# A change to a kernel

A Trainium2 kernel in raw Bass. Each change is traced through the code before it is run; then its result is given, and at the end why.

## The inputs

From the reference program:

~~~python
D_MODEL = 1024
BATCH = 1
SEQ = 512
DEPTH = 2
N_MEM = 256
N_MIXERS = 2
N_GLA = (DEPTH + 1) // 2
N_CONV = DEPTH // 2
GLA_HEADS = 4
GLA_DK = 128
GLA_DV = 256
GLA_QK = GLA_HEADS * GLA_DK
GLA_V = GLA_HEADS * GLA_DV
GLA_GATE_RANK = 16
GLA_GATE_NORM = 16.0
GLA_CHUNK = 64
CONV_CH = D_MODEL
CONV_WIDTH = 31
MEM_HEADS = 4
MEM_DH = 128
MEM_W = MEM_HEADS * MEM_DH
D_FF = 2816
ALPHA = (2 * DEPTH) ** 0.25
BETA = (8 * DEPTH) ** -0.25
LN_EPS = 1e-5
RMS_EPS = 1e-6
GLA_IN = 2 * GLA_QK + 2 * GLA_V + GLA_GATE_RANK + MEM_W
GLA_OUT_IN = GLA_V + MEM_W
CONV_IN = 2 * CONV_CH + MEM_W
CONV_OUT_IN = CONV_CH + MEM_W
kernel_name = "hybrid_gla_conformer_deepnorm_memory"
_drawn_inputs = setup_inputs
def setup_inputs(seed: int = 0) -> dict:
    key = jax.random.key(seed)
    ks = jax.random.split(key, 20)
    nrm = lambda k, shape, s: jax.random.normal(k, shape, jnp.float32) * s
    return {
        "x": nrm(ks[0], (BATCH, SEQ, D_MODEL), 1.0),
        "mem": nrm(ks[1], (BATCH, N_MEM, D_MODEL), 1.0),
        "ln_g": 1.0 + nrm(ks[2], (DEPTH, 3, D_MODEL), 0.01),
        "ln_b": nrm(ks[3], (DEPTH, 3, D_MODEL), 0.01),
        "ffn1_w_gu": nrm(ks[4], (DEPTH, D_MODEL, 2 * D_FF), D_MODEL ** -0.5),
        "ffn1_w_down": nrm(ks[5], (DEPTH, D_FF, D_MODEL), BETA * D_FF ** -0.5),
        "ffn2_w_gu": nrm(ks[6], (DEPTH, D_MODEL, 2 * D_FF), D_MODEL ** -0.5),
        "ffn2_w_down": nrm(ks[7], (DEPTH, D_FF, D_MODEL), BETA * D_FF ** -0.5),
        "mem_w_kv": nrm(ks[8], (DEPTH, D_MODEL, 2 * MEM_W), D_MODEL ** -0.5),
        "gla_w_in": nrm(ks[9], (N_GLA, D_MODEL, GLA_IN), D_MODEL ** -0.5),
        "gla_w_gate2": nrm(ks[10], (N_GLA, GLA_GATE_RANK, GLA_QK), GLA_GATE_RANK ** -0.5),
        "gla_b_gate": nrm(ks[11], (N_GLA, GLA_QK), 0.01),
        "gla_g_onorm": 1.0 + nrm(ks[12], (N_GLA, GLA_DV), 0.01),
        "gla_w_out": nrm(ks[13], (N_GLA, GLA_OUT_IN, D_MODEL), BETA * GLA_OUT_IN ** -0.5),
        "conv_w_in": nrm(ks[14], (N_CONV, D_MODEL, CONV_IN), D_MODEL ** -0.5),
        "conv_w_dw": nrm(ks[15], (N_CONV, CONV_WIDTH, CONV_CH), CONV_WIDTH ** -0.5),
        "conv_b_dw": nrm(ks[16], (N_CONV, CONV_CH), 0.01),
        "conv_ln_g": 1.0 + nrm(ks[17], (N_CONV, CONV_CH), 0.01),
        "conv_ln_b": nrm(ks[18], (N_CONV, CONV_CH), 0.01),
        "conv_w_out": nrm(ks[19], (N_CONV, CONV_OUT_IN, D_MODEL), BETA * CONV_OUT_IN ** -0.5),
    }
def setup_inputs(seed=0):
    import zlib
    import numpy as np
    out = dict(_drawn_inputs(seed))
    spreads = {}
    factors = {'gla_w_gate2': 3.108,
     'gla_b_gate': 24.252,
     'gla_g_onorm': 55.629,
     'conv_b_dw': 8.0,
     'conv_ln_g': 53.668,
     'conv_ln_b': 54.165,
     'mem': 3.328,
     'mem_w_kv': 3.24}
    for name, (base, spread) in spreads.items():
        noise = np.random.default_rng([zlib.crc32(name.encode()), seed]).standard_normal(out[name].shape)
        drawn = base * np.exp(spread * noise) if base else spread * noise
        out[name] = __import__('jax').numpy.asarray(drawn.astype(out[name].dtype))
    for name, factor in factors.items():
        out[name] = (out[name] * factor).astype(out[name].dtype)
    return out
~~~

## The kernel

This version passes the check below. Parts that the changes do not touch are left out, as marked.

~~~python
from contextlib import ExitStack
import concourse.bass as bass
from concourse import mybir
ALU = mybir.AluOpType
ACT = mybir.ActivationFunctionType
F32 = mybir.dt.float32
F32R = mybir.dt.float32r
I32 = mybir.dt.int32
AX_X = mybir.AxisListType.X
P = 128
SEQ = 512
D = 1024
DK = D // P
# ... lines 14 to 18 left out
HEADS = 4
# ... lines 20 to 24 left out
PAD = WIDTH - 1
# ... lines 26 to 42 left out
FFN_N = [8, 70, 108, 168]
GLA_N, GLA_OUT_N = 46, 62
CONV_N, CONV_OUT_N = 146, 160
DIAG_N = CONV_N + 10
N_CHUNKS = 206
DOWN_K = [4, 4, 7, 7]
# ... lines 49 to 58 left out
PLAIN = 2
# ... lines 60 to 67 left out
UNIT = [0, 2, 4, 6, 8, 9, 11]
# ... lines 69 to 97 left out
def build(nc, a, out):
# ... lines 99 to 101 left out
    with ExitStack() as ctx:
        def sem(name):
            return ctx.enter_context(nc.semaphore(name))
# ... lines 105 to 114 left out
        tiny = sb("tiny", [P, 72])
# ... lines 116 to 118 left out
        ones = sb("ones", [P, P])
# ... lines 120 to 127 left out
        raw = sb("raw", [P, 2, 8, 256])
        whi = sb("whi", [P, 2, 8, 256], F32R)
        wlo = sb("wlo", [P, 2, 8, 256], F32R)
# ... lines 131 to 169 left out
        _, _, b_hi_c, _, b_lo_c = views(("conv_in3", [P, DK, PAD + SEQ], F32), ("align_c3", [P, SEQ - DK * PAD % SEQ], F32),
# ... lines 171 to 194 left out
        T_SUM = [(x11, x12, x11), (x12, x12, x22), (x22, x22, x11), (x21, x21, x22)]
# ... lines 196 to 200 left out
        rows_loaded, first_loaded, consts, gate_w_loaded = (
            sem(n) for n in ("rows_loaded", "first_loaded", "consts", "gate_w_loaded"))
        x_loaded = [sem("x_loaded0"), sem("x_loaded1")]
        mem_loaded = [sem("mem_loaded0"), sem("mem_loaded1")]
        raw_loaded = [sem("raw_loaded0"), sem("raw_loaded1")]
        hi_ready, lo_ready, w_used = sem("hi_ready"), sem("lo_ready"), sem("w_used")
        tr_done, tr_evac = sem("tr_done"), sem("tr_evac")
        mem_hi_ready, mem_ready = sem("mem_hi_ready"), sem("mem_ready")
        kv_evac, kv_stored, kv_loaded, first_hi, first_lo = (
            sem(n) for n in ("kv_evac", "kv_stored", "kv_loaded", "first_hi", "first_lo"))
        silu_done, mul_done, h_hi_done, h_done = (
            sem(n) for n in ("silu_done", "mul_done", "h_hi_done", "h_done"))
        y_even, y_evac, res_done, u0_ready, u_acc, q_acc, sq_done = (
            sem(n) for n in ("y_even", "y_evac", "res_done", "u0_ready", "u_acc", "q_acc", "sq_done"))
        shift_mm, shift_ready, stats_mm, stat_step, var_ready, rs_ready, rstd_diag, mean_mm, rstd_mm = (
            sem(n) for n in ("shift_mm", "shift_ready", "stats_mm", "stat_step", "var_ready",
                             "rs_ready", "rstd_diag", "mean_mm", "rstd_mm"))
        y_half, u_half, sq_half, q_half = (sem(n) for n in ("y_half", "u_half", "sq_half", "q_half"))
        centred, normed, affine_done, x_hi_ready, x_ready = (
            sem(n) for n in ("centred", "normed", "affine_done", "x_hi_ready", "x_ready"))
        gla_evac, z_mm, gate_act, gate_in, gate_chain, exps, prods = (
            sem(n) for n in ("gla_evac", "z_mm", "gate_act", "gate_in", "gate_chain",
                             "exps", "prods"))
        scores_mm, max_done, neg_max_done, p_exp, inv_done, p_norm, pt_mm, pt_evac, mo_mm, mo_hi_done, mo_done = (
            sem(n) for n in ("scores_mm", "max_done", "neg_max_done", "p_exp", "inv_done", "p_norm",
                             "pt_mm", "pt_evac", "mo_mm", "mo_hi_done", "mo_done"))
        kdt_mm, kdt_evac, att_mm, att_evac, ds_mm, state_done, o_mm, o_read, ss_done = (
            sem(n) for n in ("kdt_mm", "kdt_evac", "att_mm", "att_evac", "ds_mm", "state_done",
                             "o_mm", "o_read", "ss_done"))
        reset_done, att_clear, tap_init = sem("reset_done"), sem("att_clear"), sem("tap_init")
        rms_mm, rms_var, rms_rs, rms_diag, rms_bcast, y_scaled, y_ready, y_hi_done, y_done, gla_masks = (
            sem(n) for n in ("rms_mm", "rms_var", "rms_rs", "rms_diag", "rms_bcast", "y_scaled",
                             "y_ready", "y_hi_done", "y_done", "gla_masks"))
        diag_built, diag_stored = sem("diag_built"), sem("diag_stored")
        diag_loaded = [sem("diag_loaded0"), sem("diag_loaded1")]
        early_loaded, early_hi_done, early_done, early_stored = (
            sem(n) for n in ("early_loaded", "early_hi_done", "early_done", "early_stored"))
        conv_lo_loaded = [sem("conv_lo_loaded0"), sem("conv_lo_loaded1")]
        w_sum, ex_hi_ready, ex_lo_ready, part_mm, part_done, t_sum, t_hi_ready, t_ready = (
            sem(n) for n in ("w_sum", "ex_hi_ready", "ex_lo_ready", "part_mm", "part_done", "t_sum", "t_hi_ready", "t_ready"))
        conv_evac, glu_done, taps_done, conv_pad, tap_split, cin_hi_done, cin_done = (
# ... lines 242 to 248 stand in the diff
            def load(n, s, src, free=None):
                if not isinstance(n, int) or n >= 2:
                    if free is None:
                        sp.wait_ge(lo_ready, n - 1)
                    else:
                        sp.wait_ge(hi_ready, free)
                sp.dma_start(raw[:, s, 0:src.shape[1], 0:src.shape[2]], src).then_inc(raw_loaded[s], 16)
            def cols(w, c0, width=256):
                return w[:, :, bass.ds(c0, width)]
            def ffn(f):
# ... lines 259 to 261 left out
                n0 = FFN_N[f]
# ... lines 263 to 269 left out
                else:
# ... lines 271 to 279 left out
                    if f < 3:
# ... lines 281 to 283 left out
                        sp.wait_ge(x_ready, x_base((LN_GLA_OUT, LN_FFN[1])[f - 1]) + DK)
# ... lines 285 to 294 left out
                def down_loads(p, cs):
                    for c in cs:
                        k, kc = sum(DOWN_K[:c]), DOWN_K[c]
# ... lines 298 to 305 left out
            def diagonals(g):
                kc = TAPS_K[g]
                sp.wait_ge(w_used, DIAG_N + g - 1)
                for half, to in enumerate((whi, wlo)):
# ... lines 310 to 334 left out
            mem = a["mem"][0].rearrange("(b p) d -> p b d", p=P)
            w0 = a["mem_w_kv"][0].rearrange("(k p) n -> p k n", p=P)
            for i in range(2):
                half = slice(4 * i, 4 * i + 4)
# ... lines 339 to 345 stand in the diff
                    i = n - 5
                    sp.dma_start(xin[:, :, i * 512:(i + 1) * 512], x_rows[:, :, i * 512:(i + 1) * 512]).then_inc(x_loaded[i], 16)
            load_parameters()
            ffn(0)
# ... lines 350 to 355 left out
            sp.wait_ge(x_ready, x_base(LN_FFN[0]) + DK)
# ... lines 357 to 366 left out
            def conv_load(j, free=None):
# ... lines 368 to 370 left out
                if free is None:
                    sp.wait_ge(lo_ready, n + j - 1)
                else:
                    sp.wait_ge(hi_ready, free)
                c = CONV_BLOCK[j]
                for g in range(2):
                    sp.dma_start(raw[:, j % 2, :, g * P:(g + 1) * P],
                                 cols(w, g * D + c * P, P)).then_inc(raw_loaded[j % 2], 16)
            for j in range(4):
                conv_load(j)
            sp.wait_ge(x_ready, x_base(LN_FFN[2]) + DK)
# ... lines 382 to 384 left out
            for j in range(3, 10):
                sp.wait_ge(w_used, n + j - 1)
                for g in range(2):
                    col = 2 * D + 256 * (j - 4) + P * g if CONV_BLOCK[j] is None else g * D + CONV_BLOCK[j] * P
                    sp.dma_start(wlo[:, j % 2, :, g * P:(g + 1) * P].bitcast(F32),
# ... lines 390 to 399 left out
            for name, tiles in (("ln_g", gain), ("ln_b", offset)):
                for j in range(2):
                    row = a[name][DEPTH - 1, 2, 512 * j:512 * j + 512]
                    sp.dma_start(tiles[j], row.partition_broadcast(P)).then_inc(gain_loaded, 16)
# ... lines 404 to 413 left out
        def _(pool):
            def split_lo(n, s, kc=8, width=256, after_dve=False):
                pool.wait_ge(hi_ready, n + 1)
                if after_dve:
                    pool.wait_ge(lo_ready, n)
                nc.gpsimd.tensor_tensor(wlo[:, s, 0:kc, 0:width], raw[:, s, 0:kc, 0:width],
                                        whi[:, s, 0:kc, 0:width].bitcast(F32), ALU.subtract).then_inc(lo_ready, 1)
            def spare_lo_parts(ln, n0):
                to = a_spare(ln)
                for i in range(2):
                    pool.wait_ge(hi_ready, n0 + 4 + i + 1)
                    pool.wait_ge(lo_ready, n0 + 4 + i)
                    nc.gpsimd.tensor_tensor(to[:, 1, A_K * i:A_K * i + A_K, :], raw[:, i, 0:A_K, :],
                                            to[:, 0, A_K * i:A_K * i + A_K, :].bitcast(F32), ALU.subtract).then_inc(lo_ready, 1)
            def lo_of(base, ks, tok, lo, hi):
                for k in ks:
                    pool.wait_ge(x_hi_ready, base + k + 1)
                    if base:
                        pool.wait_ge(affine_done, base - DK + k + 1)
                    nc.gpsimd.tensor_tensor(lo[:, k, tok], u[:, k, tok], hi[:, k, tok].bitcast(F32),
                                            ALU.subtract).then_inc(x_ready, 1)
            def rsqrt(ln, h):
                part = slice(blocks(ln, h)[0], blocks(ln, h)[-1] + 1)
                pool.wait_ge(var_ready, UNIT[ln] + h + 1)
                nc.gpsimd.tensor_tensor(rs[:, part], var[:, part], minus_half[:, part], ALU.pow).then_inc(rs_ready, 1)
# ... lines 439 to 443 left out
            def weight_sums(f, i, s):
                q = summed(f, i, s)
                pool.wait_ge(raw_loaded[s], 16 * (FFN_N[f] // 2 + (3 if f == 3 else 1) + i))
# ... lines 447 to 463 left out
            nc.gpsimd.memset(ones[:, :], 1.0).then_inc(consts, 1)
            nc.gpsimd.memset(ident[:, :], 0.0).then_inc(consts, 1)
            pool.wait_ge(consts, 2)
            nc.gpsimd.affine_select(out=ident[:, :], in_=ident[:, :], compare_op=ALU.not_equal, fill=1.0,
                                    base=0, pattern=[[-1, P]], channel_multiplier=1).then_inc(consts, 1)
# ... lines 469 to 471 left out
            nc.gpsimd.tensor_tensor(w_tap_lo[:, :], w_dw[:, PE_C * WIDTH:(PE_C + 2) * WIDTH], w_tap_hi[:, :].bitcast(F32),
                                    ALU.subtract).then_inc(tap_split, 1)
# ... lines 474 to 485 left out
            for i in range(PLAIN):
                diagonal(i)
            pool.wait_ge(t_ready, 4)
            for i in range(PLAIN, FK // 2):
# ... lines 490 to 497 left out
            nc.gpsimd.affine_select(out=m, in_=m, compare_op=ALU.is_ge, fill=0.0, base=0,
# ... lines 499 to 501 left out
            for s in range(2):
                pool.wait_ge(hi_ready, GLA_N + 2 + s + 1)
                pool.wait_ge(lo_ready, GLA_N + 2 + s)
                nc.gpsimd.tensor_tensor(whi[:, s, 0:4, RANK:2 * RANK], raw[:, s, 0:4, 0:RANK],
                                        whi[:, s, 0:4, 0:RANK].bitcast(F32), ALU.subtract).then_inc(lo_ready, 1)
            split_lo(GLA_N + 5, 1, after_dve=True)
            with pool.Fori(1, 5) as i:
                split_lo(GLA_N + 4 + 2 * i, 0)
                split_lo(GLA_N + 5 + 2 * i, 1)
            split_lo(GLA_N + 14, 0)
            split_lo(GLA_N + 15, 1)
            pool.wait_ge(rms_var, 1)
            nc.gpsimd.tensor_tensor(rms_r, rms_v, minus_half, ALU.pow).then_inc(rms_rs, 1)
            split_lo(GLA_OUT_N, 0, A_K)
            split_lo(GLA_OUT_N + 1, 1, A_K)
            split_lo(GLA_OUT_N + 3, 1, B_K, after_dve=True)
            spare_lo_parts(LN_GLA_OUT, GLA_OUT_N)
            split_lo(GLA_OUT_N + 7, 1, B_K, after_dve=True)
            norm(LN_GLA_OUT)
            all_weight_sums(1)
            norm(LN_FFN[1])
            all_weight_sums(2)
            norm(LN_FFN[2])
            nc.gpsimd.memset(conv_in[:, :, 0:PAD], 0.0).then_inc(conv_pad, 1)
# ... lines 526 to 532 stand in the diff
            split_lo(CONV_OUT_N + 7, 1, B_K, after_dve=True)
            norm(LN_CONV_OUT)
            all_weight_sums(3)
            rsqrt(LN_FFN[3], 0)
            rsqrt(LN_FFN[3], 1)
        @block.scalar
        def _(act):
            def split_hi(turn, s, kc=8, width=256, late=False, used=None):
                n = 2 * turn + s
                if isinstance(n, int) and n >= N_CHUNKS:
                    return
                if not isinstance(n, int) or n >= 2:
                    act.wait_ge(w_used, n - 1 if used is None else used)
                loads = turn + 1 if not isinstance(turn, int) or n < DIAG_N else turn + 3
                if late:
                    loads = turn + 3
                elif isinstance(n, int) and CONV_N <= n < DIAG_N:
                    loads += sum(c is not None for c in CONV_BLOCK[s:n - CONV_N + 1:2])
                act.wait_ge(raw_loaded[s], 16 * loads)
                nc.scalar.copy(whi[:, s, 0:kc, 0:width], raw[:, s, 0:kc, 0:width]).then_inc(hi_ready, 1)
            def extra_hi(f, i, s):
                q = summed(f, i, s)
                act.wait_ge(w_sum, 4 * q + 4)
                nc.scalar.copy(ex_hi[s][:, 2], s4).then_inc(ex_hi_ready, 1)
                nc.scalar.copy(ex_hi[s][:, 0:2], s12[s][:, :, :, :]).then_inc(ex_hi_ready, 1)
            def next_hi(f, i, s):
                last = isinstance(i, int) and i == FK // 2 - 1
                if not isinstance(i, int) or PLAIN <= i + 1 < FK // 2:
                    act.wait_ge(w_sum, 4 * summed(f, i + 1, s) + 4)
                split_hi(FFN_N[f] // 2 + i + 1, s, DOWN_K[s] if last else 8, late=f == 3)
            def h_hi_parts(f, ks):
                for k in ks:
                    nc.scalar.copy(h_hi[:, k, :], hid[:, k, :]).then_inc(h_hi_done, 1)
            def ffn_pair(f, i):
                by_sums = not isinstance(i, int) or i >= PLAIN
                sums_next = not isinstance(i, int) or PLAIN <= i + 1 < FK // 2
                act.wait_ge(w_used, FFN_N[f] + 2 * i + 1)
# ... lines 570 to 572 left out
                if by_sums:
                    for n, b in enumerate((0, 3, 2, 1)):
                        tok = slice(n % 2 * HALF, n % 2 * HALF + HALF)
                        nc.scalar.activation(act_out[n // 2][:, tok], bank[b][:, tok], ACT.Silu).then_inc(silu_done, 1)
                else:
                    for t in range(2):
                        nc.scalar.activation(act_out[t], bank[t][:, :], ACT.Silu).then_inc(silu_done, 1)
# ... lines 580 to 584 left out
                act.wait_ge(w_used, FFN_N[f] + 2 * i + 2)
# ... lines 586 to 588 left out
                if isinstance(i, int) and i == 0:
                    if f == 0:
                        act.wait_ge(kv_stored, 64)
                    for j, (to, _, _) in enumerate(T_SUM):
                        act.wait_ge(t_sum, 4 * f + j + 1)
                        nc.scalar.copy(t_hi[:, j], to).then_inc(t_hi_ready, 1)
                if f in (1, 2) and (not isinstance(i, int) or 0 < i <= EARLY):
                    act.wait_ge(early_loaded, 16 * (EARLY * (f - 1) + i))
                    nc.scalar.copy(early_hi[:, :, :], early_raw[:, :, :]).then_inc(early_hi_done, 1)
# ... lines 598 to 619 left out
            def spare_split_hi(f):
                n = FFN_N[f] + FK + 14
                act.wait_ge(res_done, RES_BASE[LN_FFN[f]] + RES_PER * DK)
                act.wait_ge(raw_loaded[0], 16 * (n // 2 + 1 if f < 3 else n // 2 + 3))
                nc.scalar.copy(spare_hi[:, 0:DOWN_K[2], :], raw[:, 0, 0:DOWN_K[2], :]).then_inc(hi_ready, 1)
# ... lines 625 to 642 left out
            def out_proj(ln, n0):
# ... lines 644 to 646 left out
                for i in range(2):
                    act.wait_ge(raw_loaded[i], 16 * (t0 + 3 if n0 < DIAG_N else t0 + 5))
                    nc.scalar.copy(a_spare(ln)[:, 0, A_K * i:A_K * i + A_K, :], raw[:, i, 0:A_K, :]).then_inc(hi_ready, 1)
# ... lines 650 to 655 left out
            def affine(ln, h, ks, hi, g_row, b_row, func=ACT.Identity):
                tok, done = tokens(ln, h), DK * (UNIT[ln] + h)
                def rounded(k):
                    act.wait_ge(affine_done, done + k + 1)
                    nc.scalar.copy(hi[:, k, tok], u[:, k, tok]).then_inc(x_hi_ready, 1)
                for k in ks:
                    act.wait_ge(normed, done + k + 1)
# ... lines 663 to 688 left out
            def ffn(f):
# ... lines 690 to 696 left out
                if f < 3:
                    norm(LN_FFN[f], (FFN_N[f] + FK) // 2 + 8)
# ... lines 699 to 714 left out
            def probs_back(m, h):
# ... lines 716 to 718 left out
                if g:
                    act.wait_ge(mo_mm, g)
                nc.scalar.copy(probs_t[:, 0, :], bank[6][:, :]).then_inc(pt_evac, 1)
                if m == 1:
                    act.wait_ge(pt_mm, 2 * g + 2)
                    nc.scalar.copy(probs_t[:, 1, :], bank[7][:, :]).then_inc(pt_evac, 1)
            def mo_hi_copy(m, h):
                g = HEADS * m + h
                act.wait_ge(mo_mm, g + 1)
                nc.scalar.copy(mo_hi_of[m][:, h, :], bank[7][:, :]).then_inc(mo_hi_done, 1)
            def x_part(k0):
                for k in range(k0, k0 + 4):
                    act.wait_ge(tr_done, 1 + DK + k)
                    nc.scalar.copy(u[:, k, :], bank[4 + k % 4][:, :]).then_inc(tr_evac, 1)
                    act.wait_ge(tr_evac, 1 + k)
                    nc.scalar.copy(xhi[:, k, :], u[:, k, :]).then_inc(x_hi_ready, 1)
            for k in range(DK):
                act.wait_ge(tr_done, 1 + k)
                nc.scalar.copy(mem_hi[:, k, :], bank[4 + k % 4][:, 0:NMEM]).then_inc(mem_hi_ready, 1)
                if k == 3:
                    act.wait_ge(first_loaded, 16)
                    for i in (0, 2):
                        nc.scalar.copy(whi[:, 0, i:i + 2, :], raw[:, 0, i:i + 2, :]).then_inc(first_hi, 1)
# ... lines 742 to 748 stand in the diff
                for t in range(2):
                    c = n % 4
                    to = kv_t[:, n // 4, 2 * c + t, :] if c < 2 else kv_v[:, n // 4, t, (c - 2) * 256:(c - 1) * 256]
                    nc.scalar.copy(to, bank[2 * (n % 2) + t][:, 0:NMEM]).then_inc(kv_evac, 1)
                if n in (4, 5):
                    x_part(4 * (n - 4))
                if n == 6:
                    act.wait_ge(tr_done, 2 * DK + 1)
                    nc.scalar.copy(prm[:, :], bank[4][:, 0:ROWS]).then_inc(tr_evac, 1)
                    act.wait_ge(tr_done, 2 * DK + 2)
                    nc.scalar.copy(w_dw[:, :], bank[5][:, 0:DK * WIDTH]).then_inc(tr_evac, 1)
                    act.wait_ge(tr_evac, DK + 2)
                    nc.scalar.copy(w_tap_hi[:, :], w_dw[:, PE_C * WIDTH:(PE_C + 2) * WIDTH]).then_inc(tap_split, 1)
# ... lines 762 to 771 left out
            def step(j, kc=8, width=256):
                act.wait_ge(w_used, GLA_N + j + 1)
                split_hi(t0 + (j + 2) // 2, j % 2, kc, width)
# ... lines 775 to 795 left out
            def to_sbuf(dst, b):
                nc.scalar.copy(dst, bank[b][:, :]).then_inc(gla_evac, 1)
# ... lines 798 to 830 left out
            def kd_evac(h):
                act.wait_ge(kdt_mm, h + 1)
                nc.scalar.copy(bk[:, h, :], bank[4][:, :]).then_inc(kdt_evac, 1)
            def r_evac(j):
                act.wait_ge(w_used, GLA_N + 12 + j + 1)
                for t in range(2):
                    nc.scalar.activation(r_act(2 * j + t), bank[R_BANK[j][t]][:, :], ACT.Silu).then_inc(gla_evac, 1)
            kd_evac(0)
            mo_hi_copy(0, 3)
            for h in range(HEADS):
# ... lines 841 to 844 left out
                for e, tmp in ((0, exp_a), (1, exp_b)):
                    b = bank[e][:, :]
                    act.wait_ge(o_mm, 2 * h + e + 1)
                    nc.scalar.copy(u[:, 2 * h + e, :], b).then_inc(o_read, 1)
# ... lines 849 to 853 left out
            for k in range(8):
# ... lines 855 to 860 left out
                nc.scalar.copy(y_hi[:, k, :], u[:, k, :]).then_inc(y_hi_done, 1)
# ... lines 862 to 868 left out
            def gated(j):
                n, b = GLU_EVAC.index(2 * (j + 1)), 2 * (j % 2)
                act.wait_ge(w_used, CONV_N + j + 1)
                nc.scalar.copy(conv_in[:, GLU_BLOCK[n], PAD:PAD + SEQ], bank[b][:, :]).then_inc(conv_evac, 1)
# ... lines 873 to 880 left out
            for c in range(2):
                conv_step(4 + c)
                for t in range(2):
                    nc.scalar.copy(qm_c[:, 2 * c + t, :], bank[2 * c + t][:, :]).then_inc(conv_evac, 1)
# ... lines 885 to 888 left out
            act.wait_ge(x_ready, x_base(LN_FFN[2]) + DK)
# ... lines 890 to 899 left out
            for t in range(2):
                act.wait_ge(glu_done, 4 + t + 1)
                nc.scalar.copy(cin_hi[:, t, :], conv_in[:, PE_C + t, :]).then_inc(cin_hi_done, 1)
            normalise(1, 1)
            act.sem_inc(hi_ready, len(TAPS_K))
# ... lines 905 to 916 left out
            split_hi(CONV_OUT_N // 2, 0, A_K)
            probs_back(1, 3)
            mo_hi_copy(1, 3)
            squares(LN_CONV, 2)
# ... lines 921 to 930 stand in the diff
            def last_affine(h, *ks):
                affine(ln, h, ks, None, ROW_G + LN_ROW[ln] * DK, ROW_B + LN_ROW[ln] * DK)
            half_squares(ln, 0, range(6, DK))
            last_affine(0, 0, 1, 2, 3, 4)
            half_squares(ln, 1, range(6, DK))
            last_affine(0, 5, 6, 7)
            for i in range(4):
                act.wait_ge(fin_mm, i + 1)
                nc.scalar.copy(out_pairs[:, 2 * i:2 * i + 2, 0:2 * P],
                               bank[FIN_BANK[i]][:, :].rearrange("p (k r) -> p k r", k=2)).then_inc(fin_act, 1)
        @block.vector
        def _(dve):
            def split_lo(n, s, kc=8, width=256):
                dve.wait_ge(hi_ready, n + 1)
                if not isinstance(n, int) or n:
                    dve.wait_ge(lo_ready, n)
                nc.vector.tensor_tensor(wlo[:, s, 0:kc, 0:width], raw[:, s, 0:kc, 0:width],
                                        whi[:, s, 0:kc, 0:width].bitcast(F32), ALU.subtract).then_inc(lo_ready, 1)
            def extra_lo(f, i, s):
                q = summed(f, i, s)
                dve.wait_ge(ex_hi_ready, 2 * q + 1)
                nc.vector.tensor_tensor(ex_lo[s][:, 2], s4, ex_hi[s][:, 2].bitcast(F32), ALU.subtract).then_inc(ex_lo_ready, 1)
# ... lines 953 to 966 stand in the diff
            def x_sums_lo(f):
                for j, (to, _, _) in enumerate(T_SUM):
                    dve.wait_ge(t_hi_ready, 4 * f + j + 1)
                    nc.vector.tensor_tensor(t_lo[:, j], to, t_hi[:, j].bitcast(F32), ALU.subtract).then_inc(t_ready, 1)
            def h_lo_parts(f, ks):
                for k in ks:
                    dve.wait_ge(h_hi_done, FK * f + k + 1)
# ... lines 974 to 983 stand in the diff
                    dve.wait_ge(kv_stored, 64)
                for t in range(2):
                    dve.wait_ge(w_used, FFN_N[f] + 2 * i + 2)
                    dve.wait_ge(silu_done, gated_by(f, i) + t + 1)
# ... lines 988 to 993 stand in the diff
                r6, r3 = bank[b + 2][:, 0:HALF], bank[b + 3][:, HALF:SEQ]
                dve.wait_ge(part_mm, 4 * q + step + 1)
                if step == 0:
                    nc.vector.tensor_scalar(r6, r1, -1.0, None, ALU.mult).then_inc(part_done, 1)
                elif step == 1:
                    nc.vector.tensor_copy(p5_copy[:, :], r5).then_inc(part_done, 1)
                elif step == 2:
                    dve.wait_ge(part_done, 4 * q + 2)
                    nc.vector.scalar_tensor_tensor(out=r3, in0=r6, scalar=-1.0, in1=p5_copy[:, :], op0=ALU.mult,
                                                   op1=ALU.subtract).then_inc(part_done, 1)
                else:
                    nc.vector.tensor_tensor(r5, r6, p5_copy[:, :], ALU.add).then_inc(part_done, 1)
            def summed_pair(f, i):
# ... lines 1007 to 1015 stand in the diff
                    nc.vector.tensor_tensor(early_lo[:, :, :], early_raw[:, :, :], early_hi[:, :, :].bitcast(F32),
# ... lines 1017 to 1023 stand in the diff
                if last:
# ... lines 1025 to 1030 stand in the diff
                    dve.wait_ge(silu_done, gated_by(f, i) + m + 1)
                    nc.vector.tensor_tensor(hid[:, bass.ds(2 * i + m // 2, 1), tok],
                                            act_out[m // 2][:, tok].rearrange("p (a s) -> p a s", a=1),
                                            bank[b][:, tok].rearrange("p (a s) -> p a s", a=1), ALU.mult).then_inc(mul_done, 1)
            def blk(x, d):
# ... lines 1036 to 1051 left out
            def take_shift(ln):
                dve.wait_ge(y_evac, Y_BASE[ln] + 1)
                dve.wait_ge(shift_ready, ln + 1)
                nc.vector.tensor_tensor(u[:, 0, :], u[:, 0, :], shift, ALU.subtract).then_inc(u0_ready, 1)
            def scaled_x(ln, d):
# ... lines 1057 to 1060 left out
                else:
                    nc.vector.scalar_tensor_tensor(out=u[:, d, :], in0=src[:, d, :], scalar=ALPHA, in1=shift,
                                                   op0=ALU.mult, op1=ALU.subtract).then_inc(res_done, 1)
# ... lines 1064 to 1066 left out
            def residual_pair(ln, p, n_used, coef, banks, between=None, scaled=()):
                for t in range(2):
                    d = 2 * p + t
                    if t == 1 and between is not None:
                        split_lo(*between)
# ... lines 1072 to 1174 left out
            def statistics(ln, h):
                unit, bs = UNIT[ln] + h, blocks(ln, h)
                part, c0, nb = slice(bs[0], bs[-1] + 1), 2 * bs[0], len(bs)
# ... lines 1178 to 1206 left out
            def c_low(ks):
                for k in ks:
                    dve.wait_ge(x_hi_ready, x_base(LN_CONV, 0) + k + 1)
                    dve.wait_ge(affine_done, x_base(LN_CONV, 0) - DK + k + 1)
                    nc.vector.tensor_tensor(c_lo[:, k, :], u[:, k, :], c_hi[:, k, :].bitcast(F32),
                                            ALU.subtract).then_inc(x_ready, 1)
            def norm(ln, h):
                unit, tok, bs = UNIT[ln] + h, tokens(ln, h), blocks(ln, h)
                part = slice(bs[0], bs[-1] + 1)
# ... lines 1216 to 1227 left out
                nc.vector.tensor_tensor(
                    diag_rstd[:, tok].rearrange("p (b c) -> p b c", b=n),
                    ident[:, :].rearrange("p (a c) -> p a c", a=1).to_broadcast([P, n, P]),
                    rs[:, part].rearrange("p (b a) -> p b a", a=1).to_broadcast([P, n, P]), ALU.mult).then_inc(rstd_diag, 1)
# ... lines 1232 to 1242 left out
            def ffn(f):
                for i in range(PLAIN):
                    plain_pair(f, i)
                dve.wait_ge(mul_done, gated_by(f, PLAIN))
# ... lines 1247 to 1273 left out
            def probs_back(m, h):
# ... lines 1275 to 1277 left out
                if g:
                    dve.wait_ge(mo_mm, g)
                nc.vector.tensor_copy(probs_t[:, 1, :], bank[7][:, :]).then_inc(pt_evac, 1)
            def mo_lo_part(m, h):
                dve.wait_ge(mo_hi_done, HEADS * m + h + 1)
                nc.vector.tensor_tensor(mo_lo_of[m][:, h, :], bank[7][:, :], mo_hi_of[m][:, h, :].bitcast(F32),
                                        ALU.subtract).then_inc(mo_done, 1)
            def mem_low(ks):
                for k in ks:
                    dve.wait_ge(mem_hi_ready, k + 1)
                    nc.vector.tensor_tensor(mem_lo[:, k, :], bank[4 + k % 4][:, 0:NMEM], mem_hi[:, k, :].bitcast(F32),
                                            ALU.subtract).then_inc(mem_ready, 1)
            mem_low(range(4))
            for i in (0, 2):
                dve.wait_ge(first_hi, i // 2 + 1)
                nc.vector.tensor_tensor(wlo[:, 0, i:i + 2, :], raw[:, 0, i:i + 2, :], whi[:, 0, i:i + 2, :].bitcast(F32),
                                        ALU.subtract).then_inc(first_lo, 1)
            mem_low(range(4, 6))
            dve.wait_ge(hi_ready, 1)
# ... lines 1297 to 1303 stand in the diff
            nc.vector.memset(reset, 1.0).then_inc(reset_done, 1)
            dve.wait_ge(reset_done, 1)
            nc.vector.memset(reset[:, 0:SEQ:CHUNK], 0.0).then_inc(gate_chain, 1)
            def gates():
                for h in range(HEADS):
# ... lines 1309 to 1311 left out
                for h in range(HEADS):
                    dve.wait_ge(gate_in, h + 1)
                    dve.wait_ge(gate_act, 2 * HEADS + h + 1)
                    nc.vector.scalar_tensor_tensor(out=gate_exp[h], in0=bk[:, h, :], scalar=0.0, in1=gate_exp[h],
                                                   op0=ALU.min, op1=ALU.subtract).then_inc(gate_chain, 1)
# ... lines 1317 to 1319 left out
            def decayed(h):
# ... lines 1321 to 1326 left out
                nc.vector.tensor_tensor(gate_t.rearrange("p (c s) -> p c s", s=CHUNK),
                                        b_h[:, :, CHUNK - 1:CHUNK].to_broadcast([P, NCH, CHUNK]), b_h,
                                        ALU.subtract).then_inc(prods, 1)
# ... lines 1330 to 1338 left out
            split_lo(GLA_N + 4, 0)
# ... lines 1340 to 1513 left out
        def _(pe):
# ... lines 1515 to 1578 left out
            def fed_half(ln, h, s, banks):
                tok, base = tokens(ln, h), x_base(ln, h)
                for k in range(DK + 1):
                    if k < DK:
                        pe.wait_ge(x_hi_ready, base + k + 1)
# ... lines 1584 to 1587 left out
                    if k:
                        pe.wait_ge(x_ready, base + k)
# ... lines 1590 to 1595 left out
            def first_chunks(ln, n, banks0, banks1):
                if HALVED[ln] == 4:
                    pe.wait_ge(y_half, half_no(ln, 1, 5) + 1)
                for h in range(2):
                    pe.wait_ge(lo_ready, n + 1)
# ... lines 1601 to 1603 left out
                    else:
                        pe.wait_ge(lo_ready, n + 2)
                        pe.wait_ge(y_half, half_no(ln, 1, 7) + 1)
                    for k in range(DK):
                        for t, b in enumerate(banks1):
                            last = mm3_half(h, bank[b], whi[:, 1], wlo[:, 1], k, t, xhi, xlo, k, h == 0 and k == 0, k == DK - 1)
# ... lines 1610 to 1613 left out
            def plain_pair(f, i, between=None):
                n = FFN_N[f] + 2 * i
# ... lines 1616 to 1630 left out
            def seven_products(f, i, g):
# ... lines 1632 to 1634 left out
                def weight(rows, cols):
                    return whi[:, g, rows, cols], wlo[:, g, rows, cols]
                def weight_sum(j):
                    return ex_hi[g][:, j], ex_lo[g][:, j]
                def x(rows, tok):
                    return xhi[:, rows, tok], xlo[:, rows, tok]
                def x_sum(j):
                    return t_hi[:, j], t_lo[:, j]
# ... lines 1643 to 1654 stand in the diff
                product(r3, *weight_sum(2), *x(low, late))
                pe.wait_ge(part_done, 4 * q + 4)
                product(r6, *weight(low, right), *x_sum(3)).then_inc(w_used, 1)
            def down_pair(f, p):
                ln, n = LN_FFN[f], FFN_N[f] + FK + 4 * p
                k0 = 0
                for c, kc in enumerate(DOWN_K):
                    pe.wait_ge(lo_ready, n + c + 1)
# ... lines 1663 to 1666 left out
                    elif c == 0 and p == 1:
                        pe.wait_ge(mul_done, PER_FFN * (f + 1))
                    for t in range(2):
# ... lines 1670 to 1674 left out
                        elif c == len(DOWN_K) - 1:
                            last.then_inc(y_even, 1)
                    k0 += kc
            def down_halves(f):
                ln, n = LN_FFN[f], FFN_N[f] + FK + 12
                def part(h, c):
                    k0 = sum(DOWN_K[:c])
                    w_hi, w_lo = (spare_hi, spare_lo) if c == 2 else (whi[:, c % 2], wlo[:, c % 2])
                    pe.wait_ge(lo_ready, n + c + 1)
                    if c == 0:
                        pe.wait_ge(y_evac, Y_BASE[ln] + (4 if h else 2))
                    for t in range(2):
                        for k in range(k0, k0 + DOWN_K[c]):
# ... lines 1688 to 1693 left out
                        elif c == 3:
# ... lines 1695 to 1703 left out
            def shift_sum(ln, b=4):
                pe.wait_ge(y_evac, Y_BASE[ln] + 1)
                nc.tensor.matmul(bank[b][:, :], ones[:, :], u[:, 0, :], start=True, stop=True).then_inc(shift_mm, 1)
# ... lines 1707 to 1719 left out
            def out_a(ln, n0, p, m, mo_hi, mo_lo, ts=(0, 1)):
                pe.wait_ge(lo_ready, n0 + p + 1)
# ... lines 1722 to 1727 left out
            def out_b(ln, n0, p, y_h, y_l, base):
                pe.wait_ge(lo_ready, n0 + 2 + p + 1)
                if p == 0 and base is not None:
                    by_halves(0, (0, 1), y_h, y_l, base, False).then_inc(w_used, 1)
# ... lines 1732 to 1741 left out
            def out_halves(ln, n0, mo_hi, mo_lo, y_h, y_l):
                spare = a_spare(ln)
                for h in range(2):
                    for p in range(2):
                        pe.wait_ge(lo_ready, n0 + 7 + p)
# ... lines 1747 to 1789 left out
            def outputs(m, h):
# ... lines 1791 to 1797 left out
                last.then_inc(mo_mm, 1)
            def keep_busy(count):
                for _ in range(count):
                    nc.tensor.matmul(bank[0][:, 0:P], ones[:, :], ones[:, :], start=True, stop=True)
# ... lines 1802 to 1824 left out
            def parameters():
                pe.wait_ge(rows_loaded, 16 * 8)
                pe.wait_ge(tr_evac, 5)
                nc.tensor.transpose(bank[4][:, 0:ROWS], rows_in[:, :], ident[0:ROWS, 0:ROWS]).then_inc(tr_done, 1)
                pe.wait_ge(tr_evac, 6)
                for k in range(DK):
                    last = nc.tensor.transpose(bank[5][:, k * WIDTH:(k + 1) * WIDTH], dw_in[:, k * P:(k + 1) * P],
                                               ident[0:WIDTH, 0:WIDTH])
# ... lines 1833 to 1841 stand in the diff
                        if n == 0:
                            pe.wait_ge(mem_ready, k + 1)
                            if k < 4 and k % 2 == 0:
# ... lines 1845 to 1850 stand in the diff
                    for j in range(MB):
                        to, rows = bank[2 * (n % 2) + j][:, 0:256], slice(j * P, (j + 1) * P)
                        for k in range(DK):
                            nc.tensor.matmul(to, mem_hi[:, k, rows], whi[:, n % 2, k, :], start=(k == 0), stop=False)
                            nc.tensor.matmul(to, mem_hi[:, k, rows], wlo[:, n % 2, k, :], start=False, stop=False)
                            last = nc.tensor.matmul(to, mem_lo[:, k, rows], whi[:, n % 2, k, :], start=False, stop=(k == DK - 1))
# ... lines 1857 to 1874 left out
            def values(j):
                pe.wait_ge(lo_ready, n0 + 4 + j + 1)
                for b in range(TB):
                    to = bank[2 * (j % 2) + b // 2][:, (b % 2) * 256:(b % 2) * 256 + 256]
                    tok = slice(b * P, (b + 1) * P)
                    for k in range(DK):
                        nc.tensor.matmul(to, xhi[:, k, tok], whi[:, j % 2, k, :], start=(k == 0), stop=False, skip_group_check=True)
                        nc.tensor.matmul(to, xhi[:, k, tok], wlo[:, j % 2, k, :], start=False, stop=False, skip_group_check=True)
                        last = nc.tensor.matmul(to, xlo[:, k, tok], whi[:, j % 2, k, :], start=False, stop=(k == DK - 1),
                                                skip_group_check=True)
                last.then_inc(w_used, 1)
            def gates_of_r(first, count):
                for i in range(first, first + count):
                    j, k = divmod(i, DK)
                    if k == 0:
                        pe.wait_ge(lo_ready, n0 + 12 + j + 1)
# ... lines 1891 to 1898 left out
            def low_rank():
                for s in range(2):
                    pe.wait_ge(lo_ready, n0 + 2 + s + 1)
# ... lines 1902 to 2118 left out
~~~

## The check

Each version is built for the chip and then run in the instruction-level simulator with its race detector on. The run must end, and the outputs must be finite and agree with the reference within bounds. A version can fail by a data race, a semaphore race, a deadlock, NaN or inf, wrong values, a read of memory that it has not written, or a refusal by the build. The simulator fills memory that was never written with NaN and refuses most reads of bytes that still belong to an earlier tile. The race detector takes semaphore waits and drains, with what follows from them, as order. Queue order serves between TensorE's matmuls and transposes, except in the row-tile case below; on another engine it does not order a compute instruction's write after an earlier compute instruction's read, whatever the distance. It also counts as data races, when nothing orders them, two engines on one PSUM bank and 32-partition quadrant, reads included; two matmuls from different row tiles of one tiling mode into one bank and quadrant; and two Pool instructions in which different Q7 cores both read or both write the same 16 partitions, the cores being counted from each operand's start partition. A wait on an engine's compute instruction covers its earlier compute instructions. Most reads of SBUF or PSUM bytes last written under another tensor's name are refused, padding included.

## Change 1, to the kernel above

~~~diff
--- before.py
+++ after.py
@@ -242,7 +242,10 @@
             sem(n) for n in ("conv_evac", "glu_done", "taps_done", "conv_pad", "tap_split",
                              "cin_hi_done", "cin_done"))
         fin_mm, fin_act, fin_dve, out_stored = (sem(n) for n in ("fin_mm", "fin_act", "fin_dve", "out_stored"))
-        gain_loaded, fin_rows, rows_centred = (sem(n) for n in ("gain_loaded", "fin_rows", "rows_centred"))
+        gain_loaded, fin_rows, rows_centred, b_hi_done = (
+            sem(n) for n in ("gain_loaded", "fin_rows", "rows_centred", "b_hi_done"))
+        half_ready = sem("half_ready")
+        second_loaded, second_hi, second_lo = (sem(n) for n in ("second_loaded", "second_hi", "second_lo"))
         block = ctx.enter_context(nc.Block())
         @block.sync
         def _(sp):
@@ -339,7 +342,9 @@
                 sp.dma_start(mem_in[:, :, i * 512:(i + 1) * 512], mem[:, :, i * 512:(i + 1) * 512]).then_inc(mem_loaded[i], 16)
                 sp.dma_start(raw[:, 0, half, :], w0[:, half, 0:256]).then_inc(raw_loaded[0] if i else first_loaded, 16)
             x_rows = a["x"][0].rearrange("(b p) d -> p b d", p=P)
-            for n in range(1, 8):
+            sp.dma_start(raw[:, 1, 0:4, :], w0[:, 0:4, 256:512]).then_inc(second_loaded, 16)
+            sp.dma_start(raw[:, 1, 4:8, :], w0[:, 4:8, 256:512]).then_inc(raw_loaded[1], 16)
+            for n in range(2, 8):
                 w = a["mem_w_kv"][n // 4].rearrange("(k p) n -> p k n", p=P)
                 load(KV_N + n, n % 2, cols(w, n % 4 * 256))
                 if n in (5, 6):
@@ -526,7 +531,10 @@
             rsqrt(LN_CONV, 0)
             pool.wait_ge(rstd_diag, UNIT[LN_CONV] + 1)
             split_lo(CONV_OUT_N + 2, 0, B_K, after_dve=True)
-            pool.wait_ge(hi_ready, CONV_OUT_N + 4)
+            pool.wait_ge(raw_loaded[1], 16 * (CONV_OUT_N // 2 + 4))
+            pool.wait_ge(mo_mm, 2 * HEADS)
+            nc.gpsimd.tensor_copy(b_hi_c[:, :, :], raw[:, 1, :, :]).then_inc(b_hi_done, 1)
+            pool.wait_ge(b_hi_done, 1)
             pool.wait_ge(w_used, DIAG_N + len(TAPS_K))
             nc.gpsimd.tensor_tensor(b_lo_c[:, :, :], raw[:, 1, :, :], b_hi_c[:, :, :].bitcast(F32), ALU.subtract).then_inc(lo_ready, 1)
             spare_lo_parts(LN_CONV_OUT, CONV_OUT_N)
@@ -742,7 +750,10 @@
                 if k == 5:
                     act.wait_ge(raw_loaded[0], 16)
                     nc.scalar.copy(whi[:, 0, 4:8, :], raw[:, 0, 4:8, :]).then_inc(hi_ready, 1)
-            split_hi(0, 1)
+            act.wait_ge(second_loaded, 16)
+            nc.scalar.copy(whi[:, 1, 0:4, :], raw[:, 1, 0:4, :]).then_inc(second_hi, 1)
+            act.wait_ge(raw_loaded[1], 16)
+            nc.scalar.copy(whi[:, 1, 4:8, :], raw[:, 1, 4:8, :]).then_inc(hi_ready, 1)
             for n in range(8):
                 act.wait_ge(w_used, n + 1)
                 split_hi(n // 2 + 1, n % 2)
@@ -921,10 +932,10 @@
             split_hi(CONV_OUT_N // 2, 1, A_K)
             squares(LN_CONV, 3)
             split_hi(CONV_OUT_N // 2 + 1, 0, B_K)
-            act.wait_ge(raw_loaded[1], 16 * (CONV_OUT_N // 2 + 4))
-            act.wait_ge(mo_mm, 2 * HEADS)
-            nc.scalar.copy(b_hi_c[:, :, :], raw[:, 1, :, :]).then_inc(hi_ready, 1)
+            nc.scalar.activation(tiny[:, 68:69], ones[:, 0:1], ACT.Silu)
             affine(LN_CONV, 0, range(DK), c_hi, ROW_CG, ROW_CB, ACT.Silu)
+            act.wait_ge(b_hi_done, 1)
+            act.sem_inc(hi_ready, 1)
             out_proj(LN_CONV_OUT, CONV_OUT_N)
             ffn(3)
             ln = LN_FFN[3]
@@ -953,14 +964,11 @@
                 dve.wait_ge(ex_hi_ready, 2 * q + 2)
                 nc.vector.tensor_tensor(ex_lo[s][:, 0:2], s12[s][:, :, :, :], ex_hi[s][:, 0:2].bitcast(F32),
                                         ALU.subtract).then_inc(ex_lo_ready, 1)
-            def x_sums(f):
+            def x_sums(f, js):
                 base = x_base((None, LN_GLA_OUT, LN_FFN[1], LN_CONV_OUT)[f]) if f else 0
-                for j, (to, plus, minus) in enumerate(T_SUM):
-                    if f:
-                        dve.wait_ge(x_hi_ready, base + (DK if j else DK // 2))
-                        dve.wait_ge(x_ready, base + (0, DK // 2, DK, DK)[j])
-                    else:
-                        dve.wait_ge(x_ready, DK)
+                dve.wait_ge(x_ready, base + DK)
+                for j in js:
+                    to, plus, minus = T_SUM[j]
                     if j:
                         dve.wait_ge(t_sum, 4 * f + j)
                     nc.vector.tensor_tensor(to, plus, minus, ALU.subtract).then_inc(t_sum, 1)
@@ -974,10 +982,16 @@
                     nc.vector.tensor_tensor(h_lo[:, k, :], hid[:, k, :], h_hi[:, k, :].bitcast(F32), ALU.subtract).then_inc(h_done, 1)
             def plain_pair(f, i):
                 if i == 0:
-                    x_sums(f)
+                    x_sums(f, (0, 1))
                 else:
                     x_sums_lo(f)
-                split_lo(FFN_N[f] + 2 * i + 2, 0)
+                if f == 0 and i + 1 == PLAIN:
+                    half_lo(FFN_N[f] + 2 * i + 2, 0, 0)
+                    half_lo(FFN_N[f] + 2 * i + 2, 0, 1)
+                else:
+                    split_lo(FFN_N[f] + 2 * i + 2, 0)
+                if i == 0:
+                    x_sums(f, (2, 3))
                 if i + 1 == PLAIN:
                     extra_lo(f, i + 1, 0)
                 if f + i == 0:
@@ -988,6 +1002,15 @@
                     nc.vector.tensor_tensor(hid[:, 2 * i + t, :], act_out[t], bank[UP_BANKS[i][t]][:, :], ALU.mult).then_inc(mul_done, 1)
                 if i + 1 < PLAIN:
                     split_lo(FFN_N[f] + 2 * i + 3, 1)
+            def half_lo(n, s, part):
+                ks = slice(4 * part, 4 * part + 4)
+                dve.wait_ge(hi_ready, n + 1)
+                dve.wait_ge(lo_ready, n)
+                done = nc.vector.tensor_tensor(wlo[:, s, ks, :], raw[:, s, ks, :], whi[:, s, ks, :].bitcast(F32), ALU.subtract)
+                if part:
+                    done.then_inc(lo_ready, 1)
+                else:
+                    done.then_inc(half_ready, 1)
             def combine(f, i, g, step):
                 q, b = summed(f, i, g), 4 * g
                 r1, r5 = bank[b][:, 0:HALF], bank[b + 1][:, HALF:SEQ]
@@ -1007,9 +1030,15 @@
                 n, last = FFN_N[f] + 2 * i, isinstance(i, int)
                 for step in range(3):
                     combine(f, i, 0, step)
-                split_lo(n + 1, 1)
-                combine(f, i, 0, 3)
-                extra_lo(f, i, 1)
+                if f == 0:
+                    half_lo(n + 1, 1, 0)
+                    combine(f, i, 0, 3)
+                    extra_lo(f, i, 1)
+                    half_lo(n + 1, 1, 1)
+                else:
+                    split_lo(n + 1, 1)
+                    combine(f, i, 0, 3)
+                    extra_lo(f, i, 1)
                 if f in (1, 2):
                     dve.wait_ge(early_hi_done, EARLY * (f - 1) - 1 + i)
                     dve.wait_ge(early_stored, 16 * (EARLY * (f - 1) - 1 + i))
@@ -1017,7 +1046,10 @@
                                             ALU.subtract).then_inc(early_done, 1)
                 for step in range(3):
                     combine(f, i, 1, step)
-                split_lo(n + 2, 0, DOWN_K[0] if last else 8)
+                if f == 0 and not last:
+                    half_lo(n + 2, 0, 0)
+                else:
+                    split_lo(n + 2, 0, DOWN_K[0] if last else 8)
                 if last:
                     h_lo_parts(f, range(2))
                 combine(f, i, 1, 3)
@@ -1025,6 +1057,8 @@
                     h_lo_parts(f, range(2, KEPT))
                 else:
                     extra_lo(f, i + 1, 0)
+                    if f == 0:
+                        half_lo(n + 2, 0, 1)
                 dve.wait_ge(w_used, n + 2)
                 for m, b in enumerate((4, 7, 6, 5)):
                     tok = slice(m % 2 * HALF, m % 2 * HALF + HALF)
@@ -1297,7 +1331,13 @@
             nc.vector.tensor_tensor(wlo[:, 0, 4:8, :], raw[:, 0, 4:8, :], whi[:, 0, 4:8, :].bitcast(F32),
                                     ALU.subtract).then_inc(lo_ready, 1)
             mem_low(range(6, 8))
-            for n in range(1, 10):
+            dve.wait_ge(second_hi, 1)
+            nc.vector.tensor_tensor(wlo[:, 1, 0:4, :], raw[:, 1, 0:4, :], whi[:, 1, 0:4, :].bitcast(F32),
+                                    ALU.subtract).then_inc(second_lo, 1)
+            dve.wait_ge(hi_ready, 2)
+            nc.vector.tensor_tensor(wlo[:, 1, 4:8, :], raw[:, 1, 4:8, :], whi[:, 1, 4:8, :].bitcast(F32),
+                                    ALU.subtract).then_inc(lo_ready, 1)
+            for n in range(2, 10):
                 split_lo(n, n % 2)
             ffn(0)
             dve.wait_ge(x_ready, x_base(LN_FFN[0]) + DK)
@@ -1643,12 +1683,16 @@
                 top, low, left, right = slice(0, 4), slice(4, 8), slice(0, P), slice(P, 2 * P)
                 early, late = slice(0, HALF), slice(HALF, SEQ)
                 pe.wait_ge(mul_done if g else silu_done, gated_by(f, i))
-                pe.wait_ge(lo_ready, FFN_N[f] + 2 * i + g + 1)
+                if f:
+                    pe.wait_ge(lo_ready, FFN_N[f] + 2 * i + g + 1)
+                else:
+                    pe.wait_ge(half_ready, q + 1)
                 product(r1, *weight(top, left), *x(top, early), True).then_inc(part_mm, 1)
                 pe.wait_ge(ex_lo_ready, 2 * q + 2)
                 product(r5, *weight_sum(0), *x_sum(0), True).then_inc(part_mm, 1)
                 pe.wait_ge(part_done, 4 * q + 1)
                 product(r6, *weight_sum(1), *x_sum(2)).then_inc(part_mm, 1)
+                pe.wait_ge(lo_ready, FFN_N[f] + 2 * i + g + 1)
                 product(r1, *weight(low, left), *x(low, early))
                 pe.wait_ge(part_done, 4 * q + 3)
                 product(r6, *weight(top, right), *x_sum(1)).then_inc(part_mm, 1)
@@ -1833,9 +1877,8 @@
                 last.then_inc(tr_done, 1)
             keep_busy(2)
             for n in range(8):
-                if n:
+                if n >= 2:
                     pe.wait_ge(lo_ready, n + 1)
-                if n >= 2:
                     pe.wait_ge(kv_evac, 2 * (n - 1))
                 if n % 4 < 2:
                     for k in range(DK):
@@ -1845,6 +1888,10 @@
                                 pe.wait_ge(first_lo, k // 2 + 1)
                             elif k == 4:
                                 pe.wait_ge(lo_ready, 1)
+                        elif n == 1 and k == 0:
+                            pe.wait_ge(second_lo, 1)
+                        elif n == 1 and k == 4:
+                            pe.wait_ge(lo_ready, 2)
                         for t in range(2):
                             last = mm3(bank[2 * (n % 2) + t][:, 0:NMEM], n % 2, k, t, mem_hi[:, k, :], mem_lo[:, k, :], k == 0, k == DK - 1)
                 else:
~~~

### Trace

**Step 1. Hunks in order.**
- Semaphores `b_hi_done`, `half_ready`, `second_loaded`, `second_hi`, `second_lo` are added.
- SP: chunk 1 is loaded into `raw[:, 1]` as two DMAs; the load loop starts at 2.
- Pool: takes over the copy into `b_hi_c`.
- ACT: chunk 1 is split in two copies.
- ACT: the `b_hi_c` copy goes; a Silu into `tiny[:, 68:69]` and a later `sem_inc(hi_ready, 1)` come.
- DVE: `x_sums` takes `js` and one wait; in `plain_pair`, sums 2 and 3 come after `split_lo`.
- DVE: `half_lo` is added and used for f = 0 in `plain_pair` and `summed_pair`.
- DVE: chunk 1 low parts in two; the loop starts at 2.
- PE: `seven_products` waits on `half_ready`, then later on `lo_ready`.
- PE: the chunk 1 waits are split.

**Step 2. Chunk 1, SP and ACT.** The DMAs write rows 0:4 (`second_loaded` 16) and 4:8 (`raw_loaded[1]` 16), columns 256:512, which is what `cols(w, 256)` gave. `raw_loaded[1]` still gains 16 once, so later multiples hold. ACT waits for each DMA before its own half, then increments `second_hi` and takes `hi_ready` from 1 to 2. The next slot-1 load, chunk 3, waits `lo_ready` 2, reached only after the second DVE subtraction. A wait on that instruction covers the first half too.

**Step 3. Chunk 1, DVE and PE.** DVE waits `second_hi` 1, writes `wlo[:, 1, 0:4]`, waits `hi_ready` 2, writes the rest and makes `lo_ready` 2. Could PE read early? At n = 1, k = 0 it waits `second_lo` 1, which implies ACT's first copy; at k = 4 it waits `lo_ready` 2. `mem_lo` was awaited for all k at n = 0. Banks 2 and 3 were also without an evacuation wait at n = 1 before, since that wait was under `n >= 2`. For n = 2..7 both waits stand. ACT's next slot-1 copy needs `w_used` 2. This part holds.

**Step 4. Pool copy into `b_hi_c`: what orders it after older accesses?** The old copy followed ACT's whole history. Pool first runs `split_lo(CONV_OUT_N + 2, 0, ...)`, which waits `hi_ready` CONV_OUT_N + 3. That increment is on `split_hi(CONV_OUT_N // 2 + 1, 0, B_K)`, the ACT instruction directly before the removed copy. So Pool inherits ACT's order up to there, and it repeats `raw_loaded[1]` and `mo_mm` 8 itself. The region is thus as well ordered as before. Operands are SBUF, and Pool already writes rounded F32R into `whi[..., RANK:2 * RANK]`, so the copy is legal.

**Step 5. Pool to Pool.** The Trainium skill's page on GPSIMD says consecutive Pool instructions are no barrier between Q7 cores. The copy and the subtraction use the same partitions, and `pool.wait_ge(b_hi_done, 1)` stands between them. PE reads both parts after `lo_ready` CONV_OUT_N + 4, set by the subtraction.

**Step 6. The `hi_ready` increment from ACT's sequencer.** Could `sem_inc` overtake an unfinished ACT copy's increment? It waits `b_hi_done` 1, which follows Pool's wait for `hi_ready` CONV_OUT_N + 3. The count is therefore exactly that, and becomes +4. `out_proj` then continues to +5 and +6, and Pool's `spare_lo_parts` asks for those.

Does it deadlock? ACT now runs `affine(LN_CONV, 0, ...)` without `raw_loaded[1]` and before `sem_inc`. That needs `normed`, which needs `rs_ready`; `rsqrt(LN_CONV, 0)` precedes the Pool copy. Pool waits for `rstd_diag` before, then `mo_mm` 8 and the taps' `w_used`, neither of which depends in the printed lines on `sem_inc`. Affected ACT waits: `mo_mm` 8 was already met in `mo_hi_copy(1, 3)`, and `b_hi_done` carries `raw_loaded[1]`.

**Step 7. The Silu into `tiny`.** Column 68 lies inside 72. `ones` is written by Pool with `consts`, and PE work that ACT has awaited used the identity written after it. The layout of `tiny` is left out, so whether column 68 belongs to another view cannot be seen; nothing printed uses it. That stays a residual risk, not a finding.

**Step 8. `x_sums`.** Does one `x_ready` wait cover the dropped `x_hi_ready` wait? `lo_of` waits `x_hi_ready` base + k + 1 before each `x_ready`, so base + DK implies all eight, and Pool's reads of `u` are done. The original also waited base + DK by j = 2. The `t_sum` waits stay: j = 2 waits 4f + 2.

New order: `split_lo(FFN_N[f] + 2, 0)` before sums 2 and 3. It needs `hi_ready` FFN_N + 3. Is ACT's copy after the `t_sum` wait? The exact line is among 570 to 588, left out, but all of them precede the `T_SUM` copies. PE's pair 0 uses `xhi` and `xlo`, not the sums. `x_sums_lo` at i = 1 follows all four.

**Step 9. `half_ready` counts for f = 0.** PLAIN is 2, FFN_N[0] is 8; pairs 2..10 are summed (22 blocks). Taking `summed` as a running number, q = 2(i − 2) + g.
- i = 1: `half_lo(12, 0, 0)` gives 1, and part 1 gives `lo_ready` 13.
- i = 2, n = 12: `half_lo(13, 1, 0)` gives 2, then `half_lo(14, 0, 0)` gives 3.
- i = 6, n = 20: q = 8 needs 9; earlier pairs left 1 + 2·4 = 9. The next gives 10 for q = 9.
- i = 10, n = 28: q = 16 needs 17 = 1 + 2·8; then 18 for q = 17. Chunk 30 uses `split_lo` with DOWN_K[0].

Each part 1 precedes the next chunk's part 0, so `dve.wait_ge(lo_ready, n)` is met.

**Step 10. Cycles and buffer reuse in the halves.** For g = 0, PE waits `lo_ready` n + 1, which DVE gave at the end of pair i − 1, before any combine of this pair. For g = 1, PE waits `half_ready`, then `ex_lo_ready`, and its `lo_ready` n + 2 comes from part 1 before `combine(f, i, 1, 0)`. Part 1 needs only `hi_ready` n + 2 and `lo_ready` n + 1, both already met by part 0. At g = 0, `combine` step 3 needs `part_mm` 4q + 4, which needs step 2: done earlier. No cycle appears.

The first PE product reads rows 0:4 only, exactly part 0. The low rows come after the moved `lo_ready` wait. x sums' low parts precede part 0 of chunk 12 on DVE, so `half_ready` 1 covers them. Overwriting `wlo` slot 0 with chunk n + 2 waits `hi_ready` n + 3, whose copy followed `w_used` n + 1. Raw reuse waits `lo_ready`, incremented only by part 1.

**Step 11. Weighing.** No fault is found. The riskiest new access is Pool's write of `b_hi_c`, closed by `pool.wait_ge(hi_ready, n + 1)` inside the preceding `split_lo` together with `pool.wait_ge(mo_mm, 2 * HEADS)`. What remains is the unseen layout of `tiny` at column 68, where an overlap would be a race or wrong values. The forecast is a pass.

Verdict before the run: it passes the check (chance of passing: 83 in 100).

### Result

The version passed the check. It also gave the right result on a Trainium2 chip.

## Why change 1 passed

A near version failed with a data race:

~~~text
RaceCondition: Single-core race (core 0)
READ(wlo) without proper synchronization with prior op WRITE(wlo) which is DVE instruction #34, but this READ is only synchronized with DVE instructions through #33.
Prior Instruction I-3382 : DVE TensorTensor wait:S[lo_ready]>=12 out=[dt.float32r@wlo_set:[[4096, 128], [1, 2048]]] in=[dt.float32@raw_set:[[4096, 128], [1, 2048]], dt.float32@whi_set:[[4096, 128], [1, 2048]]] op=AluOpType.subtract  update:S[lo_ready]++1
[cut]
~~~

From that version to this one:

~~~diff
--- before.py
+++ after.py
@@ -933,7 +933,8 @@
             squares(LN_CONV, 3)
             split_hi(CONV_OUT_N // 2 + 1, 0, B_K)
-            act.sem_inc(hi_ready, 1)
             nc.scalar.activation(tiny[:, 68:69], ones[:, 0:1], ACT.Silu)
             affine(LN_CONV, 0, range(DK), c_hi, ROW_CG, ROW_CB, ACT.Silu)
+            act.wait_ge(b_hi_done, 1)
+            act.sem_inc(hi_ready, 1)
             out_proj(LN_CONV_OUT, CONV_OUT_N)
             ffn(3)
@@ -985,11 +986,13 @@
                 else:
                     x_sums_lo(f)
-                split_lo(FFN_N[f] + 2 * i + 2, 0)
+                if f == 0 and i + 1 == PLAIN:
+                    half_lo(FFN_N[f] + 2 * i + 2, 0, 0)
+                    half_lo(FFN_N[f] + 2 * i + 2, 0, 1)
+                else:
+                    split_lo(FFN_N[f] + 2 * i + 2, 0)
                 if i == 0:
                     x_sums(f, (2, 3))
                 if i + 1 == PLAIN:
                     extra_lo(f, i + 1, 0)
-                    if f == 0:
-                        dve.sem_inc(half_ready, 1)
                 if f + i == 0:
                     dve.wait_ge(kv_stored, 64)
~~~

The easiest place to break is the new handoff for chunk 12, FFN 0's first summed chunk. For `wlo` rows 0:4, `seven_products` waits only on `pe.wait_ge(half_ready, q + 1)` before its first product reads them. In the passing version `done.then_inc(half_ready, 1)` sits on the DVE subtraction that wrote those rows, so the count means they have landed. The low rows wait for `lo_ready` later.

The near version wrote chunk 12 with one `split_lo`, and then, after `extra_lo`, issued `dve.sem_inc(half_ready, 1)`. The PSUM page says a sequencer instruction waits only for earlier work to be dispatched, so an increment on one is no completion signal; the increment belongs on the producing engine instruction, or on a drain.

The message fits. The prior write waits `lo_ready` >= 12, which is `split_lo(8 + 2 + 2, 0)`, and covers 2048 columns, the full 8 by 256. The reader is ordered only through DVE #33, one short of #34. The reader is not named; it is likely PE's first product, since `ex_lo_ready` is awaited only after it.

The near version's `act.sem_inc(hi_ready, 1)` without `act.wait_ge(b_hi_done, 1)` also differed. The message does not concern it, and no run of that difference alone is shown.

The trace in hindsight. The forecast was right. Steps 9 and 10 decided it: counts of 1, 9 and 17 before q = 0, 8 and 16 recount correctly, and the rows match part 0. They did not spell out that `half_ready` rides on the subtraction itself, the point the near version missed; step 6 raised that kind of question only for `hi_ready`, and closed it with `b_hi_done`.

Step 7 left the layout of `tiny` open, and the pass settles that column 68 does no harm there. Step 8's order of ACT's chunk copy against the `T_SUM` copies, and step 9's numbering by `summed`, rested on left-out lines; the pass is consistent with both.

To carry over. When a wait is moved to a new semaphore that announces part of a buffer, check that the increment is attached to the engine instruction that wrote that part or to a later compute instruction of that engine, or that it stands on or behind an explicit drain or behind a wait that covers the write; a standalone `sem_inc` behind it with no such wait or drain between does not show that the write has completed.
